# A change to a kernel

A Trainium2 kernel in raw Bass for eight cores. Each change is traced through the code before it is run; then its result is given, and at the end why.

## The inputs

From the reference program:

~~~python
D_MODEL = 1024
BATCH = 2
SEQ = 8192
DEPTH = 1
GRID_W = 64
HEAD_DIM = 64
ATTN_WIDTH = D_MODEL // 2
N_HEADS = ATTN_WIDTH // HEAD_DIM
N_KV_HEADS = max(1, N_HEADS // 4)
KV_WIDTH = N_KV_HEADS * HEAD_DIM
CONV_CH = D_MODEL - ATTN_WIDTH
CONV_GROUPS = 8
CONV_GROUP_DIM = CONV_CH // CONV_GROUPS
MIX_WIDTH = ATTN_WIDTH + CONV_CH
IN_COLS = ATTN_WIDTH + 2 * KV_WIDTH + 2 * CONV_CH
CONV_WIDTH = 31
FFN_CONV_WIDTH = 3
D_FF = (11 * D_MODEL // 4 + 127) // 128 * 128
ROPE_THETA = 10000.0
ROPE_FREQS = HEAD_DIM // 4
Q_BLOCK = 128
EPS = 1e-6
ALPHA = (2.0 * DEPTH) ** 0.25
BETA = (8.0 * DEPTH) ** -0.25
def setup_inputs(seed: int = 0) -> dict:
    key = jax.random.key(seed)
    ks = jax.random.split(key, 24)
    f32 = jnp.float32
    def nrm(k, shape, scale):
        return jax.random.normal(k, shape, f32) * scale
    def gain(k, shape):
        return 1.0 + 0.02 * jax.random.normal(k, shape, f32)
    x = jax.random.normal(ks[0], (BATCH, SEQ, D_MODEL), f32)
    c = jax.random.normal(ks[1], (BATCH, D_MODEL), f32)
    w_ada = nrm(ks[2], (DEPTH, D_MODEL, 6 * D_MODEL), 0.5 * D_MODEL ** -0.5)
    b_ada = nrm(ks[3], (DEPTH, 6 * D_MODEL), 0.01)
    col_scale = jnp.concatenate([jnp.ones((ATTN_WIDTH + KV_WIDTH,), f32),
                                 jnp.full((KV_WIDTH,), BETA, f32),
                                 jnp.ones((2 * CONV_CH,), f32)])
    w_in = nrm(ks[4], (DEPTH, D_MODEL, IN_COLS), D_MODEL ** -0.5) * col_scale
    q_norm_g = gain(ks[5], (DEPTH, HEAD_DIM))
    k_norm_g = gain(ks[6], (DEPTH, HEAD_DIM))
    conv_dw_w = nrm(ks[7], (DEPTH, CONV_WIDTH, CONV_CH), CONV_WIDTH ** -0.5)
    conv_dw_b = nrm(ks[8], (DEPTH, CONV_CH), 0.02)
    conv_ln_g = gain(ks[9], (DEPTH, CONV_CH))
    conv_ln_b = nrm(ks[10], (DEPTH, CONV_CH), 0.02)
    w_conv_pw2 = nrm(ks[11], (DEPTH, CONV_CH, CONV_CH), BETA * CONV_CH ** -0.5)
    attn_out_g = gain(ks[12], (DEPTH, N_HEADS, HEAD_DIM))
    conv_out_g = gain(ks[13], (DEPTH, CONV_GROUPS, CONV_GROUP_DIM))
    w_o = nrm(ks[14], (DEPTH, MIX_WIDTH, D_MODEL), BETA * MIX_WIDTH ** -0.5)
    ln1_g = gain(ks[15], (DEPTH, D_MODEL))
    ln1_b = nrm(ks[16], (DEPTH, D_MODEL), 0.02)
    w_up = nrm(ks[17], (DEPTH, D_MODEL, 2 * D_FF), D_MODEL ** -0.5)
    ffn_dw_w = nrm(ks[18], (DEPTH, FFN_CONV_WIDTH, 2 * D_FF), FFN_CONV_WIDTH ** -0.5)
    ffn_dw_b = nrm(ks[19], (DEPTH, 2 * D_FF), 0.02)
    w_down = nrm(ks[20], (DEPTH, D_FF, D_MODEL), BETA * D_FF ** -0.5)
    ln2_g = gain(ks[21], (DEPTH, D_MODEL))
    ln2_b = nrm(ks[22], (DEPTH, D_MODEL), 0.02)
    return {"x": x, "c": c, "w_ada": w_ada, "b_ada": b_ada, "w_in": w_in,
            "q_norm_g": q_norm_g, "k_norm_g": k_norm_g,
            "conv_dw_w": conv_dw_w, "conv_dw_b": conv_dw_b,
            "conv_ln_g": conv_ln_g, "conv_ln_b": conv_ln_b, "w_conv_pw2": w_conv_pw2,
            "attn_out_g": attn_out_g, "conv_out_g": conv_out_g, "w_o": w_o,
            "ln1_g": ln1_g, "ln1_b": ln1_b, "w_up": w_up,
            "ffn_dw_w": ffn_dw_w, "ffn_dw_b": ffn_dw_b, "w_down": w_down,
            "ln2_g": ln2_g, "ln2_b": ln2_b}
~~~

## The kernel

This version passes the check below. Parts that the changes do not touch are left out, as marked.

~~~python
# ... lines 1 to 4 stand in the diff
from concourse.bass_utils import run_bass_kernel_spmd
F32 = mybir.dt.float32
BF16 = mybir.dt.bfloat16
ALU = mybir.AluOpType
AF = mybir.ActivationFunctionType
AX = mybir.AxisListType
OUT = "out"
D = 1024
# ... lines 13 to 18 left out
NKT = SEQ // 128
NG = SEQ // 512
NQB = OWN // 128
HW = OWN + 32
ALPHA = 2.0 ** 0.25
# ... lines 24 to 26 left out
BATCHES = ((0, 8), (8, 15), (15, 22))
# ... lines 28 to 55 left out
OWNPOS = (1, 5, 9, 13)
# ... lines 57 to 71 left out
def number_uses():
    use = {}
    def put(*key):
        use[key] = len(use)
    for ph, c in CONV_ORDER:
# ... lines 77 to 87 left out
        elif ph == "B":
            for t in range(n + 1):
                if t < n:
                    put("zT", c, t)
                if t >= 1:
                    put("pw", c, t - 1)
        elif ph == "C":
            for t in range(n):
                put("cT", c, t)
    for w in (4, 0, 1, 2, 3):
        n = 1 if w == 4 else 4
# ... lines 99 to 106 stand in the diff
            put("uT", w, kp)
        if w == 4:
            put("upx")
            continue
        for u in range(44):
            put("up", w, u)
        for tp in range(2):
            for hf in range(2):
                put("dn", w, 2 * tp, hf)
                put("dn", w, 2 * tp + 1, hf)
    return use
USE = number_uses()
def build_program():
# ... lines 120 to 142 left out
    NA = 53120
    with contextlib.ExitStack() as st:
        arena_t = st.enter_context(nc.sbuf_tensor("arena", [128, NA], F32))
        ps = st.enter_context(nc.psum_tensor("ps", [128, 8, 512], F32))
        AR = Arena(arena_t[:, :], NA)
        table = {}
        def S(name):
            if name not in table:
                table[name] = st.enter_context(nc.semaphore(name))
            return table[name]
        def psb(b):
            return ps[:, b, :].bitcast(BF16)
        vecs = AR.alloc([NV], F32)
        mod = AR.alloc([64], F32)
# ... lines 157 to 197 left out
        gbc = arena_t[:, gate_end // 4:NA].rearrange("p (a b) -> p a b", a=2)
# ... lines 199 to 209 left out
        a_recx = AR.alloc([2], F32)
# ... lines 211 to 215 left out
        cbc = AR.alloc([3, 512], F32)
        hc = AR.alloc([5, 512], F32)
        th = AR.alloc([5, 512], F32)
# ... lines 219 to 222 left out
        mp = hsq.bitcast(BF16).rearrange("p (a b) -> p a b", a=2)
# ... lines 224 to 242 left out
        yb = [gflat[:, i * 1024:(i + 1) * 1024] for i in range(2)]
# ... lines 244 to 247 left out
        aTt = [AR.alloc([4, 128], BF16) for _ in range(2)]
        xr = [AR.alloc([1024], F32) for _ in range(2)]
        carry = AR.alloc([44, 2], F32)
# ... lines 251 to 305 left out
        UB, UPREV, last = {}, {}, [(-1, None)] * 3
# ... lines 307 to 311 left out
        TBANK = (0, 1, 7, 0)
# ... lines 313 to 328 left out
            return "pe_f", USE[("dn", w, 2 * (p // 2) + 1, p % 2)] + 1
        WO_TICKS = {w: 1 + 4 * (1 if w == 4 else 4) + 4 + 4 for w in range(5)}
# ... lines 331 to 342 stand in the diff
                if p >= 2:
                    e.wait_ge(S("xn_a"), NRM[p - 2])
# ... lines 345 to 364 left out
            for (dst, src) in ((gkq, gkq_d), (gbc, badag_d), (rke[0:32], ropee_d)):
                e.dma_start(out=dst, in_=src).then_inc(S("const_in"), 16)
# ... lines 367 to 374 left out
            e.dma_start(out=cbc, in_=cbc_d).then_inc(S("cbc_in"), 16)
# ... lines 376 to 404 left out
            def load_x(src, rows):
# ... lines 406 to 408 left out
                e.dma_start(out=xr[n % 2][0:rows, :], in_=src).then_inc(S(f"xr_in{n % 2}"), 16)
# ... lines 410 to 434 left out
            def job_dn(w):
                for p in range(4):
                    tp, hf = divmod(p, 2)
                    if hf == 0:
                        if p == 0:
                            e.wait_ge(S("x1_out0"), 16 * (3 + 2 * w))
                            e.wait_ge(S("x1_out1"), 16 * (2 + 2 * w))
# ... lines 442 to 458 left out
        def prog_pool(e):
# ... lines 460 to 475 left out
            def rope_pool(r):
# ... lines 477 to 482 left out
                kv = r_kg[b].rearrange("p u d -> p (u d)").rearrange("p (o i h f) -> p o i h f", o=O, h=2, f=16)
# ... lines 484 to 493 left out
                e.tensor_tensor(out=r_t1[b][:n], in0=r_t1[b][:n], in1=r_t2[b][:n], op=ALU.add).then_inc(S("rp_add"), 1)
# ... lines 495 to 508 left out
            def fold_one():
                i = fold[0]
                if i >= 30:
                    return
                e.wait_ge(S("stg_in"), 16 * (i + 1))
                if i == 0:
# ... lines 515 to 521 stand in the diff
                    e.tensor_scalar_mul(out=wo[:, i, :], in0=stg, scalar1=vcol(V_OG + i)).then_inc(S("fold"), 1)
                else:
                    if i >= 10:
                        e.wait_ge(S(f"wdn_st{i % 2}"), 16 * ((i - 8) // 2))
                    e.tensor_tensor(out=stb[i % 2], in0=stg, in1=gbc[:, 1, :], op=ALU.mult).then_inc(S("fold"), 1)
                fold[0] += 1
            def affine(c):
# ... lines 529 to 531 left out
                for t in range(conv_nt(c)):
                    i = 4 * c + t
                    row = 4 if c == 4 else t
                    e.wait_ge(S("cv_zn"), i + 1)
                    e.tensor_tensor(out=hc[:n, row, :], in0=hc[:n, row, :], in1=cbc[:n, 0, :], op=ALU.mult).then_inc(S("cv_g"), 1)
                    e.wait_ge(S("cv_g"), i + 1)
                    e.tensor_tensor(out=hc[:n, row, :], in0=hc[:n, row, :], in1=cbc[:n, 1, :], op=ALU.add).then_inc(S("cv_b"), 1)
# ... lines 539 to 564 left out
            def job_wo(w):
# ... lines 566 to 568 left out
                def tail(t):
# ... lines 570 to 574 left out
                    e.tensor_scalar(out=u2n[:rows, t, :], in0=x1b[i % 2][:rows, :], scalar1=fmv2[i % 2][:rows, 0:1], scalar2=frs2[i % 2][:rows, 0:1],
                                    op0=ALU.subtract, op1=ALU.mult).then_inc(S("u2n_rdy"), 1)
# ... lines 577 to 597 left out
            def stores(w, tp):
                for t in (2 * tp, 2 * tp + 1):
# ... lines 600 to 602 left out
                    e.dma_start(out=out_d[r0:r0 + 128, :], in_=yb[t % 2]).then_inc(S(f"out{t % 2}"), 16)
# ... lines 604 to 611 left out
        def prog_pe(e):
# ... lines 613 to 721 left out
            NITEM = NQB * NKT
            def qk(G):
                qb, kt = divmod(G, NKT)
                if G >= 2:
                    e.wait_ge(S("exp_rdy"), G - 1)
# ... lines 727 to 730 left out
            def att(G):
# ... lines 732 to 737 left out
                e.wait_ge(S("exp_rdy"), G + 1)
# ... lines 739 to 748 left out
            def window(w, ticks, job):
                done = 0
                for s in range(256):
                    att(256 * w + s)
                    while done < (s + 1) * ticks // 256:
# ... lines 754 to 764 stand in the diff
                c0 = 0 if c == 4 else 2 + 512 * c + 128 * t
                if i == 0:
# ... lines 767 to 770 left out
                bk = bank(u)
                for j in range(31):
                    mm = e.matmul(ps[:n, bk, i * 128:(i + 1) * 128], lhsT=Hp[:, i, c0 + j:c0 + j + n], rhs=dg[:, i, j, :], start=(j == 0), stop=(j == 30))
# ... lines 774 to 794 left out
            def conv_cT(c, t):
                u = USE[("cT", c, t)]
                n = 2 if c == 4 else 128
                row = 4 if c == 4 else t
# ... lines 799 to 872 left out
            def wo_aT(w, t):
                u = USE[("aT", w, t)]
                e.wait_ge(S("at_ao"), 4 * w + t + 1)
                bk = take(u)
                for i in range(4):
                    mm = e.transpose(psb(bk)[:, i * 128:(i + 1) * 128], ao[w % 2][:, t, i * 128:(i + 1) * 128], ident)
                mm.then_inc(S("pe_f"), 1)
            def wo_mm(w, t, hf, half):
# ... lines 881 to 886 left out
                c0 = 0 if w == 4 else 2 + 512 * w + 128 * t
                for k in range(4 * half, 4 * half + 4):
                    if k < 4:
                        lt = aTx[:, k, :] if w == 4 else aTt[t % 2][:, k, :]
                    else:
                        lt = cT[:, k - 4, c0:c0 + n]
                    mm = e.matmul(ps[:n, bank(u), :], lhsT=lt, rhs=wo[:, k, hf * 512:(hf + 1) * 512], start=(k == 0), stop=(k == 7))
                if half == 1:
                    mm.then_inc(S("pe_f"), 1)
            def job_wo(w):
# ... lines 897 to 899 left out
                if w < 4:
                    wo_aT(w, 0)
# ... lines 902 to 909 stand in the diff
                    yield
                for kp in range(4):
# ... lines 912 to 915 left out
                    for kk in range(2):
                        kc = 2 * kp + kk
                        for t in range(n):
                            mm = e.transpose(psb(bk)[:, kk * 512 + t * 128:kk * 512 + t * 128 + rows], u2n[:rows, t, kc * 128:(kc + 1) * 128], ident[:rows, :rows])
# ... lines 920 to 953 left out
            def job_dn(w):
                for p in range(4):
                    tp, hf = divmod(p, 2)
                    us = [USE[("dn", w, 2 * tp + k, hf)] for k in range(2)]
                    for i in range(11):
# ... lines 959 to 962 left out
                        for k in range(2):
# ... lines 964 to 971 left out
                            elif k == 1:
# ... lines 973 to 976 left out
            def ffn(w):
                if w == 0:
                    yield from job_wo(4)
                    yield from job_upx()
# ... lines 981 to 989 stand in the diff
            def mine(ins):
                ins.then_inc(S("dve_self"), 1)
# ... lines 992 to 1000 left out
            e.tensor_tensor(out=c_act, in0=vecs[:, V_C:V_C + 8], in1=c_tmp, op=ALU.mult).then_inc(S("c_rdy"), 1)
# ... lines 1002 to 1020 left out
            def offset(p):
# ... lines 1022 to 1026 left out
                e.scalar_tensor_tensor(out=nmr[b][:n, 0:k], in0=mv[b][:n, 0:k, 0], scalar=-1.0, in1=rstd[b][:n, 0:k], op0=ALU.mult, op1=ALU.mult).then_inc(S("st_nmr"), 1)
            def uT_evac(p):
# ... lines 1029 to 1031 left out
                for kk in range(2):
                    ev = e.tensor_scalar(out=uT(p)[:, 6 + kk, :n], in0=psb(TBANK[3])[:, kk * 512:kk * 512 + n], scalar1=mcol(M_SC1P + 6 + kk), scalar2=mcol(M_SH1 + 6 + kk),
# ... lines 1034 to 1036 left out
                ev.then_inc(S("ut_d"), 1)
            def rope_kg(r):
# ... lines 1039 to 1048 left out
                if t is None:
                    src = ps[:, 2, :].rearrange("p (t h d) -> p h t d", t=4, h=2)
                    dst = r_kg[b].rearrange("p (h t) d -> p h t d", h=2)
                    gain = gkq[:, 0, :].unsqueeze(1).unsqueeze(1).broadcast_to([128, 2, 4, 64])
                else:
                    src = ps[:n, 5, :].rearrange("p (u d) -> p u d", u=8)
                    dst = r_kg[b][:n]
                    gain = gkq[:n, 1, :].unsqueeze(1).broadcast_to([n, 8, 64])
                e.tensor_tensor(out=dst, in0=src, in1=gain, op=ALU.mult).then_inc(S("rp_kg"), 1)
            def rope_t1(r):
# ... lines 1059 to 1061 left out
                if t is None:
                    k = KVN[g]
                    C, O, I = rk[k % 2][:, 0, :], 2, 256
                    e.wait_ge(S(f"rk_in{k % 2}"), 16 * (k // 2 + 1))
                elif g == HALO:
                    C, O, I = rke[:n, 0, :], 8, 64
                else:
                    C, O, I = rkq[:, 0, t * 64:(t + 1) * 64], 8, 64
# ... lines 1070 to 1074 left out
                e.tensor_tensor(out=t1[:n].rearrange("p (o i) -> p o i", o=O), in0=r_kg[b][:n].rearrange("p u d -> p (u d)").rearrange("p (o i) -> p o i", o=O),
                                in1=C.unsqueeze(1).broadcast_to([n, O, I]), op=ALU.mult).then_inc(S("rp_t1"), 1)
            def rope_ms(r):
# ... lines 1078 to 1080 left out
                e.tensor_reduce(out=r_ms[r % 2][:n], in_=r_sq[r % 2][:n], axis=AX.X, op=ALU.add).then_inc(S("rp_ms"), 1)
            def rope_out(r):
# ... lines 1083 to 1088 left out
                dst = r_out[r % 3][:n].rearrange("p (t h d) -> p h t d", t=4, h=2)
                e.tensor_tensor(out=dst, in0=r_t1[b][:n].rearrange("p (h t) d -> p h t d", h=2),
                                in1=r_ms[b][:n].rearrange("p (h t) -> p h t", h=2).unsqueeze(3).broadcast_to([n, 2, 4, 64]), op=ALU.mult).then_inc(S("rp_out"), 1)
            def glu(q, i):
# ... lines 1093 to 1104 left out
                else:
                    c0 = 17 + 512 * OWNPOS.index(q)
                    e.scalar_tensor_tensor(out=Hp[:, i, c0:c0 + 512], in0=tg[u % 2], scalar=1.0, in1=pa, op0=ALU.add, op1=ALU.mult).then_inc(S("glu_h"), 1)
# ... lines 1108 to 1114 left out
            e.tensor_scalar_add(out=mod[:, M_SC1P:M_SC1P + 8], in0=mod[:, M_SC1:M_SC1 + 8], scalar1=1.0).then_inc(S("mod1_rdy"), 1)
# ... lines 1116 to 1154 left out
            for i in range(4):
                for j in range(31):
                    dd = e.tensor_scalar_mul(out=dg[:, i, j, :], in0=ident, scalar1=vcol(V_DW + 31 * i + j))
                dd.then_inc(S("dg_rdy"), 1)
            def att_norm(qb):
# ... lines 1160 to 1166 left out
                for kv in range(2):
                    e.tensor_tensor(out=a_on[:, 4 * kv:4 * kv + 4, :], in0=po[:, kv, :, 0:64],
                                    in1=a_rec[:, 4 * kv:4 * kv + 4].unsqueeze(2).broadcast_to([128, 4, 64]), op=ALU.mult).then_inc(S("at_on"), 1)
# ... lines 1170 to 1172 left out
                e.tensor_reduce(out=a_ms, in_=a_sq, axis=AX.X, op=ALU.add).then_inc(S("at_ms"), 1)
            def att_out(qb):
                w, t = divmod(qb, 4)
                e.wait_ge(S("at_rs"), qb + 1)
                e.tensor_tensor(out=ao[w % 2][:, t, :].rearrange("p (u d) -> p u d", u=8), in0=a_on, in1=a_ms.unsqueeze(2).broadcast_to([128, 8, 64]),
                                op=ALU.mult).then_inc(S("at_ao"), 1)
            def window(w, ticks, job):
                done = 0
                for s in range(256):
                    qb, k = divmod(256 * w + s, NKT)
                    if k == 63:
                        att_norm(qb)
                    if k == 5 and qb >= 1:
                        att_out(qb - 1)
                    while done < (s + 1) * ticks // 256:
                        next(job)
                        done += 1
            def filled(u):
                e.wait_ge(S("pe_f"), u + 1)
            def conv_evac(c, t):
                i = 4 * c + t
                u = USE[("cv", c, t)]
# ... lines 1195 to 1202 stand in the diff
                e.wait_ge(S("cv_mv"), i + 1)
            def conv_zn(c):
                n = 2 if c == 4 else 128
                e.wait_ge(S("cv_rs"), c + 1)
                for t in range(conv_nt(c)):
                    row = 4 if c == 4 else t
                    e.tensor_scalar(out=hc[:n, row, :], in0=hc[:n, row, :], scalar1=cmv[:n, row, 0:1], scalar2=crs[:n, row:row + 1],
                                    op0=ALU.subtract, op1=ALU.mult).then_inc(S("cv_zn"), 1)
            def conv_z(c):
                n = 2 if c == 4 else 128
                for t in range(conv_nt(c)):
                    row = 4 if c == 4 else t
                    e.wait_ge(S("cv_th"), 4 * c + t + 1)
                    dst = zbx if c == 4 else zb[:, t, :]
                    e.scalar_tensor_tensor(out=dst[:n], in0=th[:n, row, :], scalar=1.0, in1=hc[:n, row, :], op0=ALU.add, op1=ALU.mult).then_inc(S("cv_z"), 1)
                e.wait_ge(S("cv_z"), 4 * c + conv_nt(c))
            def conv_hp(c, t):
                u = USE[("pw", c, t)]
# ... lines 1221 to 1228 stand in the diff
                row = 4 if c == 4 else t
                e.tensor_tensor(out=hsq[:n], in0=th[:n, row, :], in1=th[:n, row, :], op=ALU.mult).then_inc(S("cv_sq"), 1)
                e.wait_ge(S("cv_sq"), i + 1)
                e.tensor_reduce(out=hms[:n, row, :], in_=hsq[:n].rearrange("p (u d) -> p u d", u=8), axis=AX.X, op=ALU.add).then_inc(S("cv_ms"), 1)
                e.wait_ge(S("cv_ms"), i + 1)
            def conv_out(c):
                n = 2 if c == 4 else 128
                e.wait_ge(S("cv_r2"), c + 1)
                for t in range(conv_nt(c)):
                    row = 4 if c == 4 else t
                    e.tensor_tensor(out=cb[:n, row, :].rearrange("p (u d) -> p u d", u=8), in0=th[:n, row, :].rearrange("p (u d) -> p u d", u=8),
                                    in1=hms[:n, row, :].unsqueeze(2).broadcast_to([n, 8, 64]), op=ALU.mult).then_inc(S("cv_out"), 1)
                e.wait_ge(S("cv_out"), 4 * c + conv_nt(c))
            on8 = a_onx[0:8, 0:2, :]
            def mini_norm():
                for kv in range(2):
                    u = USE[("miniV", kv)]
# ... lines 1246 to 1253 stand in the diff
            def mini_out():
                e.wait_ge(S("mini_rs"), 1)
                for d in range(2):
                    mm = e.tensor_tensor(out=mini[0:8, :, d, :], in0=on8, in1=a_msx[0:8, 0:2].unsqueeze(2).broadcast_to([8, 2, 64]), op=ALU.mult)
                    mm.then_inc(S("mini_ao"), 1)
            def mini_evac():
                u = USE[("miniW", 0)]
                filled(u)
                for kv in range(2):
                    for hh in range(2):
                        hp = slice(64 * hh, 64 * hh + 64)
                        src = psb(bank(u))[hp, 8 * kv:8 * kv + 8].rearrange("p (jj hh q) -> p hh jj q", jj=2, hh=2)
# ... lines 1266 to 1284 stand in the diff
                mine(e.tensor_scalar_mul(out=cbc[:, 0:2, :], in0=cbc[:, 0:2, :], scalar1=0.5))
                wait_mine()
# ... lines 1287 to 1317 left out
            def ln1_half(w, t, hf):
# ... lines 1319 to 1321 left out
                X = 0 if w == 4 else 1 + 8 * w + t
                hs = slice(hf * 512, (hf + 1) * 512)
                filled(u)
                if hf == 0:
# ... lines 1326 to 1333 stand in the diff
                    return
                bs.then_inc(S("xr_free"), 1)
                wait_mine()
                e.wait_ge(S("xr_free"), X + 1)
                e.bn_aggr(out=fmv[i % 2][:n], in_=f6[:n]).then_inc(S("ln_mv1"), 1)
                e.wait_ge(S("ln_mv1"), i + 1)
            def ln1_out(w, t):
# ... lines 1341 to 1351 left out
                e.scalar_tensor_tensor(out=x1b[i % 2][:n], in0=y, scalar=frs[i % 2][:n], in1=lnbc[:n, 1, :], op0=ALU.mult, op1=ALU.add).then_inc(S("x1_rdy"), 1)
# ... lines 1353 to 1358 left out
            def uT_evac(w, kp):
# ... lines 1360 to 1362 left out
                for kk in range(2):
                    kc = 2 * kp + kk
                    dd = e.tensor_scalar(out=u2T[:, kc, :n], in0=psb(bank(u))[:, kk * 512:kk * 512 + n], scalar1=mcol(M_SC2P + kc), scalar2=mcol(M_SH2 + kc),
# ... lines 1366 to 1372 stand in the diff
                for t in range(n + 1):
                    for q in range(4):
# ... lines 1375 to 1385 left out
            def job_upx():
                for n in range(43):
# ... lines 1388 to 1395 stand in the diff
            def edges():
                w0 = vecs[:, V_FW:V_FW + 44]
                w1 = vecs[:, V_FW + 44:V_FW + 88]
                mine(e.tensor_tensor(out=edge[:, :, 0], in0=carry[:, :, 0], in1=w0, op=ALU.mult))
                mine(e.tensor_tensor(out=edge[:, :, 1], in0=carry[:, :, 1], in1=w1, op=ALU.mult))
                wait_mine()
                mine(e.tensor_tensor(out=edge[:, :, 0], in0=edge[:, :, 0], in1=edge[:, :, 1], op=ALU.add))
                wait_mine()
                mine(e.tensor_tensor(out=edge[:, :, 1], in0=carry[:, :, 1], in1=w0, op=ALU.mult))
                wait_mine()
            def conv3(w, n):
# ... lines 1407 to 1410 left out
                pp = ps[:, bank(u), :]
                a = gates[:, cc - lo, :] if is_gate else vb[cc % 2]
                w0, w1, w2 = (vcol(V_FW + j * 44 + ch) for j in range(3))
                filled(u)
                if w < 3:
                    mine(e.tensor_copy(out=carry[:, ch, :], in_=pp[:, 510:512]))
                    mine(e.tensor_scalar(out=a, in0=pp, scalar1=w2, scalar2=vcol(V_FB + ch), op0=ALU.mult, op1=ALU.add))
                    wait_mine()
                else:
                    e.wait_ge(S("tap2"), n + 1)
                    mine(e.tensor_scalar(out=a[:, 511:512], in0=pp[:, 511:512], scalar1=fw2m[:, ch:ch + 1], scalar2=vcol(V_FB + ch), op0=ALU.mult, op1=ALU.add))
# ... lines 1422 to 1435 stand in the diff
            def job_up(w):
                for n in range(44):
                    yield
                    if n == 0:
                        e.wait_ge(S("x1_out0"), 16 * (3 + 2 * w))
                        e.wait_ge(S("x1_out1"), 16 * (2 + 2 * w))
# ... lines 1442 to 1446 left out
            def dn_half(w, t, hf):
                u = USE[("dn", w, t, hf)]
                o = 4 * w + t
                X = 1 + 8 * w + 4 + t
                hs = slice(hf * 512, (hf + 1) * 512)
                filled(u)
                if hf == 0:
# ... lines 1454 to 1461 stand in the diff
                        if k == 0:
                            mine(bs)
                    bs.then_inc(S("xr_free"), 1)
                    wait_mine()
                    e.wait_ge(S("xr_free"), X + 1)
                    e.bn_aggr(out=fmv[t % 2], in_=f6).then_inc(S("ln_mv3"), 1)
                    e.wait_ge(S("ln_mv3"), o + 1)
            def ln2_out(w, t):
# ... lines 1470 to 1474 left out
                e.scalar_tensor_tensor(out=y, in0=y, scalar=frs[t % 2], in1=lnbc[:, 3, :], op0=ALU.mult, op1=ALU.add).then_inc(S("y2_rdy"), 1)
# ... lines 1476 to 1491 left out
            def ffn(w):
                if w == 0:
                    yield from job_wo(4)
                    yield from job_upx()
# ... lines 1496 to 1505 stand in the diff
            def mine(ins):
                ins.then_inc(S("act_self"), 1)
# ... lines 1508 to 1510 left out
            def rsqrt(ap_in, ap_out, n, scale):
                mine(e.activation(out=ap_out, in_=ap_in, func=AF.Ln, scale=scale, bias=eps_col[:n]))
                wait_mine()
                return e.activation(out=ap_out, in_=ap_out, func=AF.Exp, scale=-0.5)
            e.wait_ge(S("vecs_in"), 16)
            e.activation(out=c_tmp, in_=vecs[:, V_C:V_C + 8], func=AF.Exp, scale=-1.0).then_inc(S("c_exp"), 1)
# ... lines 1517 to 1520 left out
            def normalise(p):
# ... lines 1522 to 1526 left out
                for t in range(g_tiles(p)):
                    e.activation(out=xn[b][:n, t, :], in_=xs[b][:n, t, :], func=AF.Identity, scale=rstd[b][:n, t:t + 1], bias=nmr[b][:n, t:t + 1]).then_inc(S("xn_a"), 1)
            def st_evac(p, kps):
                n = 32 if p == HALO else 512
                for kp in kps:
# ... lines 1532 to 1534 left out
                    for kk in range(2):
                        kc = 2 * kp + kk
                        ev = e.activation(out=uT(p)[:, kc, :n], in_=psb(TBANK[kp])[:, kk * 512:kk * 512 + n], func=AF.Identity, scale=mcol(M_SC1P + kc), bias=mcol(M_SH1 + kc))
                        if kk == 0:
                            mine(ev)
                    ev.then_inc(S("ut_a"), 1)
            def st_v(p):
# ... lines 1542 to 1545 left out
                e.activation(out=Vx[:, k0:k0 + 4, :, 0:64], in_=ps[:, 3, :].rearrange("p (t h d) -> p t h d", t=4, h=2), func=AF.Identity).then_inc(S("v_cp"), 1)
            def rope_sq(r):
# ... lines 1548 to 1552 left out
                if t is None:
                    src = ps[:, 2, :].rearrange("p (t h d) -> p h t d", t=4, h=2)
                    dst = r_sq[r % 2].rearrange("p (h t) d -> p h t d", h=2)
                else:
                    src = ps[:n, 5, :].rearrange("p (u d) -> p u d", u=8)
                    dst = r_sq[r % 2][:n]
                e.activation(out=dst, in_=src, func=AF.Square).then_inc(S("rp_sq"), 1)
# ... lines 1560 to 1563 left out
            def rope_ev(r):
# ... lines 1565 to 1567 left out
                if t is None:
                    e.activation(out=kT[:, 512 * TOK[p]:512 * (TOK[p] + 1)], in_=src, func=AF.Identity).then_inc(S("kt_ev"), 1)
                elif p != HALO:
                    e.activation(out=qT[:, 4 * OWNPOS.index(p) + t, :], in_=src, func=AF.Identity).then_inc(S("kt_ev"), 1)
                else:
                    e.activation(out=qTe, in_=src.rearrange("p (j n) -> p j n", j=4)[:, :, 15:17], func=AF.Identity).then_inc(S("kt_ev"), 1)
            def glu_t(q, i):
# ... lines 1575 to 1579 left out
                e.activation(out=tg[u % 2][:, :n], in_=ps[:, GBANK[(q, i)][1], :n], func=AF.Tanh, scale=0.5).then_inc(S("glu_t"), 1)
# ... lines 1581 to 1615 left out
            NITEM = NQB * NKT
            def exp(G):
# ... lines 1618 to 1620 left out
                e.activation(out=P[G % NP], in_=ps[:, 2 * (G % 2):2 * (G % 2) + 2, :], func=AF.Exp, scale=0.125).then_inc(S("exp_rdy"), 1)
# ... lines 1622 to 1624 left out
            def window(w, ticks, job):
                done = 0
                for s in range(256):
                    G = 256 * w + s
                    if G + LEAD < NITEM:
                        exp(G + LEAD)
                    qb, k = divmod(G, NKT)
                    if k == 3 and qb >= 1:
                        att_rs(qb - 1)
                    while done < (s + 1) * ticks // 256:
                        next(job)
                        done += 1
            def filled(u):
# ... lines 1638 to 1650 stand in the diff
            def job_conv():
                for ph, c in CONV_ORDER:
                    n = 2 if c == 4 else 128
                    nt = conv_nt(c)
                    r0 = 4 if c == 4 else 0
                    for k in range(conv_ticks(ph, c)):
                        if ph == "F" and k < 2:
                            flush_ev(NRU - 1 + k)
                        elif ph == "S" and k % 2 == 1:
# ... lines 1660 to 1662 left out
                        if ph == "A" and c >= 1 and k == 1 or ph == "Z":
                            cc = c if ph == "Z" else c - 1
                            m = 2 if cc == 4 else 128
                            for t in range(conv_nt(cc)):
                                row = 4 if cc == 4 else t
                                e.wait_ge(S("cv_b"), 4 * cc + t + 1)
                                e.activation(out=th[:m, row, :], in_=hc[:m, row, :], func=AF.Tanh).then_inc(S("cv_th"), 1)
# ... lines 1670 to 1680 left out
                        if ph == "C":
                            c0 = 0 if c == 4 else 2 + 512 * c + 128 * k
# ... lines 1683 to 1686 left out
            window(0, CONV_TICKS, job_conv())
            stage_end(e, "act", 2)
            def uT_evac(w, kp):
                u = USE[("uT", w, kp)]
                n = 2 if w == 4 else 512
                filled(u)
                for kk in range(2):
                    kc = 2 * kp + kk
# ... lines 1695 to 1701 stand in the diff
                base = 0 if w == 4 else 1 + 4 * w
                if w < 4:
                    evac_T(USE[("aT", w, 0)], aTt[0], 128)
# ... lines 1705 to 1712 stand in the diff
                            if i >= 2:
                                e.wait_ge(S("x1_rdy"), i - 1)
                            rsqrt(fmv[i % 2][:rows, 1:2], frs[i % 2][:rows], rows, 1.0).then_inc(S("ln_r1"), 1)
# ... lines 1716 to 1729 left out
            def job_up(w):
                for n in range(44):
                    ch, b, is_gate = UNITS[n]
                    yield
                    if w == 3:
                        u = USE[("up", w, n)]
                        filled(u)
                        cc = ch % NFC
                        if is_gate:
                            dst = gates[:, cc - BATCHES[b][0], :]
                            if b >= 1:
                                e.wait_ge(S("gt_rdy"), NFC * w + BATCHES[b][0])
                        else:
                            dst = vb[cc % 2]
                            if cc >= 2:
                                e.wait_ge(S("gt_rdy"), NFC * w + cc - 1)
                        e.activation(out=dst, in_=ps[:, bank(u), :], func=AF.Identity, scale=vcol(V_FW + 88 + ch), bias=vcol(V_FB + ch)).then_inc(S("tap2"), 1)
# ... lines 1747 to 1768 left out
            def ffn(w):
                if w == 0:
                    yield from job_wo(4)
                    yield from idle(44)
# ... lines 1773 to 1782 stand in the diff
            def _(e):
                prog_sp(e)
            @block.tensor
            def _(e):
                prog_pe(e)
            @block.vector
            def _(e):
                prog_dve(e)
            @block.scalar
            def _(e):
                prog_act(e)
            @block.gpsimd
            def _(e):
# ... lines 1796 to 1806 left out
    S = np.concatenate([-np.sin(ang_r), np.sin(ang_r), -np.sin(ang_c), np.sin(ang_c)], axis=1).astype(np.float32)
# ... lines 1808 to 1876 left out
~~~

## The check

Each version is built for the chip and then run in the instruction-level simulator with its race detector on. The run must end, and the outputs must be finite and agree with the reference within bounds. A version can fail by a data race, a semaphore race, a deadlock, NaN or inf, wrong values, a read of memory that it has not written, or a refusal by the build. The simulator fills memory that was never written with NaN and refuses most reads of bytes that still belong to an earlier tile.

## Change 1, to the kernel above

~~~diff
--- before.py
+++ after.py
@@ -1,4 +1,5 @@
 import contextlib
+import itertools
 import numpy as np
 import concourse.bass as bass
 import concourse.mybir as mybir
@@ -99,8 +100,10 @@
         if w < 4:
             put("aT", w, 0)
         for t in range(n):
-            if t + 1 < n:
+            if t + 1 < n and (w, t) != (3, 2):
                 put("aT", w, t + 1)
+            if (w, t) == (3, 3):
+                put("aT", w, t)
             put("wo", w, t, 0)
             put("wo", w, t, 1)
         for kp in range(4):
@@ -331,12 +334,19 @@
         UP_TICKS = 88
         DN_TICKS = 44 + 4
         GAP = 3
+        EARLY = 1 + 4 * 3
         def ffn_ticks(w):
             n = WO_TICKS[w] + UP_TICKS + GAP + DN_TICKS
             return n + (WO_TICKS[4] + 44 if w == 0 else 0)
         CONV_TICKS = sum(conv_ticks(ph, c) for ph, c in CONV_ORDER)
+        TAIL0 = USE[("aT", 3, 3)]
+        TAILB = (6 + TAIL0 % 2, 7 - TAIL0 % 2, 0, 1, 2, 3)
         def bank(u):
-            return 6 + u % 2
+            return 6 + u % 2 if u < TAIL0 else TAILB[(u - TAIL0) % 6]
+        def bank_sem(u):
+            return f"bk{u % 2}" if u < TAIL0 else f"tb{(u - TAIL0) % 6}"
+        def bank_count(u):
+            return u // 2 + 1 if u < TAIL0 else (u - TAIL0) // 6 + 1
         def prog_sp(e):
             e.dma_start(out=vecs, in_=vecs_d).then_inc(S("vecs_in"), 16)
             def load_x(p):
@@ -515,7 +525,7 @@
                     e.wait_ge(S("pe_f"), USE[("md", 7)] + 1)
                     for h in range(4):
                         u = USE[("md", h)]
-                        e.wait_ge(S(f"bk{u % 2}"), u // 2 + 1)
+                        e.wait_ge(S(bank_sem(u)), bank_count(u))
                 if i < 8:
                     e.tensor_tensor(out=stg, in0=stg, in1=gbc[:, 0, :], op=ALU.mult).then_inc(S("fold_a"), 1)
                     e.wait_ge(S("fold_a"), i + 1)
@@ -754,11 +764,16 @@
                         next(job)
                         done += 1
             def take(u):
-                if u >= 2:
-                    e.wait_ge(S(f"bk{u % 2}"), u // 2)
+                if u < TAIL0 + 2:
+                    if u >= 2:
+                        e.wait_ge(S(bank_sem(u - 2)), bank_count(u - 2))
+                elif u < TAIL0 + 6:
+                    e.wait_ge(S("exp_rdy"), NITEM)
+                else:
+                    e.wait_ge(S(bank_sem(u - 6)), bank_count(u - 6))
                 return bank(u)
             def evacuated(u):
-                e.wait_ge(S(f"bk{u % 2}"), u // 2 + 1)
+                e.wait_ge(S(bank_sem(u)), bank_count(u))
             def conv_chunk(c, t, i):
                 u = USE[("cv", c, t)]
                 n = 2 if c == 4 else 128
@@ -902,8 +917,10 @@
                 yield
                 for t in range(n):
                     for q in range(4):
-                        if q == 0 and t + 1 < n:
+                        if q == 0 and t + 1 < n and (w, t) != (3, 2):
                             wo_aT(w, t + 1)
+                        if q == 0 and (w, t) == (3, 3):
+                            wo_aT(w, t)
                         wo_mm(w, t, q // 2, q % 2)
                         yield
                 for q in range(4):
@@ -981,9 +998,11 @@
                 yield from job_wo(w)
                 yield from job_up(w)
                 yield from job_dn(w)
-            for w in range(1, 4):
+            for w in range(1, 3):
                 window(w, ffn_ticks(w - 1), ffn(w - 1))
-            for _ in ffn(3):
+            last = ffn(3)
+            window(3, ffn_ticks(2) + EARLY, itertools.chain(ffn(2), itertools.islice(last, EARLY)))
+            for _ in last:
                 pass
         def prog_dve(e):
             own_n = [0]
@@ -1195,8 +1214,8 @@
                 n = 2 if c == 4 else 128
                 row = 4 if c == 4 else t
                 filled(u)
-                e.scalar_tensor_tensor(out=hc[:n, row, :], in0=ps[:n, bank(u), :], scalar=0.5, in1=cbc[:n, 2, :], op0=ALU.mult, op1=ALU.add).then_inc(S(f"bk{u % 2}"), 1)
-                e.wait_ge(S(f"bk{u % 2}"), u // 2 + 1)
+                e.scalar_tensor_tensor(out=hc[:n, row, :], in0=ps[:n, bank(u), :], scalar=0.5, in1=cbc[:n, 2, :], op0=ALU.mult, op1=ALU.add).then_inc(S(bank_sem(u)), 1)
+                e.wait_ge(S(bank_sem(u)), bank_count(u))
                 mine(e.bn_stats(out=c6[:n], in_=hc[:n, row, :]))
                 wait_mine()
                 e.bn_aggr(out=cmv[:n, row, :], in_=c6[:n]).then_inc(S("cv_mv"), 1)
@@ -1221,8 +1240,8 @@
                 n = 2 if c == 4 else 128
                 row = 4 if c == 4 else t
                 filled(u)
-                e.tensor_copy(out=th[:n, row, :], in_=ps[:n, bank(u), :]).then_inc(S(f"bk{u % 2}"), 1)
-                e.wait_ge(S(f"bk{u % 2}"), u // 2 + 1)
+                e.tensor_copy(out=th[:n, row, :], in_=ps[:n, bank(u), :]).then_inc(S(bank_sem(u)), 1)
+                e.wait_ge(S(bank_sem(u)), bank_count(u))
             def conv_ms(c, t):
                 i = 4 * c + t
                 n = 2 if c == 4 else 128
@@ -1246,8 +1265,8 @@
                     filled(u)
                     mine(e.reciprocal(out=a_recx[0:8, kv:kv + 1], in_=ps[0:8, bank(u), 64:65]))
                     wait_mine()
-                    e.tensor_scalar_mul(out=on8[:, kv, :], in0=ps[0:8, bank(u), 0:64], scalar1=a_recx[0:8, kv:kv + 1]).then_inc(S(f"bk{u % 2}"), 1)
-                    e.wait_ge(S(f"bk{u % 2}"), u // 2 + 1)
+                    e.tensor_scalar_mul(out=on8[:, kv, :], in0=ps[0:8, bank(u), 0:64], scalar1=a_recx[0:8, kv:kv + 1]).then_inc(S(bank_sem(u)), 1)
+                    e.wait_ge(S(bank_sem(u)), bank_count(u))
                 mine(e.tensor_tensor(out=a_sqx[0:8, 0:2, :], in0=on8, in1=on8, op=ALU.mult))
                 wait_mine()
                 e.tensor_reduce(out=a_msx[0:8, 0:2], in_=a_sqx[0:8, 0:2, :], axis=AX.X, op=ALU.add).then_inc(S("mini_ms"), 1)
@@ -1266,19 +1285,19 @@
                         dd = e.tensor_copy(out=aTx[hp, 2 * kv:2 * kv + 2, :], in_=src[:, hh, :, :])
                         if (kv, hh) != (1, 1):
                             mine(dd)
-                dd.then_inc(S(f"bk{u % 2}"), 1)
+                dd.then_inc(S(bank_sem(u)), 1)
             def mod_late(h):
                 u = USE[("md", h)]
                 part, hf = MOD_LATE[h // 2], h % 2
                 filled(u)
                 if h < 4:
                     k, hs = h // 2, slice(hf * 512, (hf + 1) * 512)
-                    e.tensor_tensor(out=gbc[:, k, hs], in0=ps[:, bank(u), :], in1=gbc[:, k, hs], op=ALU.add).then_inc(S(f"bk{u % 2}"), 1)
+                    e.tensor_tensor(out=gbc[:, k, hs], in0=ps[:, bank(u), :], in1=gbc[:, k, hs], op=ALU.add).then_inc(S(bank_sem(u)), 1)
                     return
                 c0 = 8 * part + 4 * hf
-                e.tensor_tensor(out=mod[:, c0:c0 + 4], in0=ps[:, bank(u), 0:4], in1=vecs[:, V_BADA + c0:V_BADA + c0 + 4], op=ALU.add).then_inc(S(f"bk{u % 2}"), 1)
+                e.tensor_tensor(out=mod[:, c0:c0 + 4], in0=ps[:, bank(u), 0:4], in1=vecs[:, V_BADA + c0:V_BADA + c0 + 4], op=ALU.add).then_inc(S(bank_sem(u)), 1)
                 if part == 4:
-                    e.wait_ge(S(f"bk{u % 2}"), u // 2 + 1)
+                    e.wait_ge(S(bank_sem(u)), bank_count(u))
                     mine(e.tensor_scalar_add(out=mod[:, M_SC2P + 4 * hf:M_SC2P + 4 * hf + 4], in0=mod[:, c0:c0 + 4], scalar1=1.0))
             def job_conv():
                 e.wait_ge(S("cbc_in"), 16)
@@ -1326,8 +1345,8 @@
                     e.wait_ge(S(f"xr_in{X % 2}"), 16 * (X // 2 + 1))
                     if w in (1, 2, 3) and t < 2:
                         e.wait_ge(S(f"out{i % 2}"), 16 * 2 * w)
-                e.scalar_tensor_tensor(out=yb[i % 2][:n, hs], in0=xr[X % 2][:n, hs], scalar=ALPHA, in1=ps[:n, bank(u), :], op0=ALU.mult, op1=ALU.add).then_inc(S(f"bk{u % 2}"), 1)
-                e.wait_ge(S(f"bk{u % 2}"), u // 2 + 1)
+                e.scalar_tensor_tensor(out=yb[i % 2][:n, hs], in0=xr[X % 2][:n, hs], scalar=ALPHA, in1=ps[:n, bank(u), :], op0=ALU.mult, op1=ALU.add).then_inc(S(bank_sem(u)), 1)
+                e.wait_ge(S(bank_sem(u)), bank_count(u))
                 bs = e.bn_stats(out=f6[:n, hf, :], in_=yb[i % 2][:n, hs])
                 if hf == 0:
                     mine(bs)
@@ -1366,7 +1385,7 @@
                                          op0=ALU.mult, op1=ALU.add)
                     if kk == 0:
                         mine(dd)
-                dd.then_inc(S(f"bk{u % 2}"), 1)
+                dd.then_inc(S(bank_sem(u)), 1)
             def job_wo(w):
                 n = 1 if w == 4 else 4
                 yield
@@ -1388,8 +1407,8 @@
                     yield
                 u = USE[("upx",)]
                 filled(u)
-                e.tensor_copy(out=carry.rearrange("p a b -> p (a b)"), in_=ps[:, bank(u), 0:88]).then_inc(S(f"bk{u % 2}"), 1)
-                e.wait_ge(S(f"bk{u % 2}"), u // 2 + 1)
+                e.tensor_copy(out=carry.rearrange("p a b -> p (a b)"), in_=ps[:, bank(u), 0:88]).then_inc(S(bank_sem(u)), 1)
+                e.wait_ge(S(bank_sem(u)), bank_count(u))
                 mine(e.tensor_scalar_mul(out=carry[:, :, 0], in0=carry[:, :, 0], scalar1=vcol(V_ML)))
                 wait_mine()
                 yield
@@ -1422,14 +1441,14 @@
                     wait_mine()
                 mine(e.scalar_tensor_tensor(out=a[:, 1:512], in0=pp[:, 0:511], scalar=w1, in1=a[:, 1:512], op0=ALU.mult, op1=ALU.add))
                 wait_mine()
-                e.scalar_tensor_tensor(out=a[:, 2:512], in0=pp[:, 0:510], scalar=w0, in1=a[:, 2:512], op0=ALU.mult, op1=ALU.add).then_inc(S(f"bk{u % 2}"), 1)
+                e.scalar_tensor_tensor(out=a[:, 2:512], in0=pp[:, 0:510], scalar=w0, in1=a[:, 2:512], op0=ALU.mult, op1=ALU.add).then_inc(S(bank_sem(u)), 1)
                 ed = e.tensor_tensor(out=a[:, 0:2], in0=a[:, 0:2], in1=edge[:, ch, :], op=ALU.add)
                 if is_gate:
                     ed.then_inc(S("cv3"), 1)
                     return
                 mine(ed)
                 wait_mine()
-                e.wait_ge(S(f"bk{u % 2}"), u // 2 + 1)
+                e.wait_ge(S(bank_sem(u)), bank_count(u))
                 e.wait_ge(S("gelu_rdy"), 3 * w + b + 1)
                 e.tensor_tensor(out=GT[:, cc, :], in0=a, in1=gates[:, cc - lo, :], op=ALU.mult).then_inc(S("gt_rdy"), 1)
                 e.wait_ge(S("gt_rdy"), NFC * w + cc + 1)
@@ -1454,8 +1473,8 @@
                     e.wait_ge(S(f"xr_in{X % 2}"), 16 * (X // 2 + 1))
                     if t >= 2:
                         e.wait_ge(S(f"out{t % 2}"), 16 * (2 * w + 1))
-                e.scalar_tensor_tensor(out=yb[t % 2][:, hs], in0=xr[X % 2][:, hs], scalar=ALPHA, in1=ps[:, bank(u), :], op0=ALU.mult, op1=ALU.add).then_inc(S(f"bk{u % 2}"), 1)
-                e.wait_ge(S(f"bk{u % 2}"), u // 2 + 1)
+                e.scalar_tensor_tensor(out=yb[t % 2][:, hs], in0=xr[X % 2][:, hs], scalar=ALPHA, in1=ps[:, bank(u), :], op0=ALU.mult, op1=ALU.add).then_inc(S(bank_sem(u)), 1)
+                e.wait_ge(S(bank_sem(u)), bank_count(u))
                 if hf == 1:
                     for k in range(2):
                         bs = e.bn_stats(out=f6[:, k, :], in_=yb[t % 2][:, k * 512:(k + 1) * 512])
@@ -1496,10 +1515,12 @@
                 yield from job_wo(w)
                 yield from job_up(w)
                 yield from job_dn(w)
-            for w in range(1, 4):
+            for w in range(1, 3):
                 window(w, ffn_ticks(w - 1), ffn(w - 1))
+            last = ffn(3)
+            window(3, ffn_ticks(2) + EARLY, itertools.chain(ffn(2), itertools.islice(last, EARLY)))
             att_out(NQB - 1)
-            for _ in ffn(3):
+            for _ in last:
                 pass
         def prog_act(e):
             own_n = [0]
@@ -1638,13 +1659,13 @@
                 e.wait_ge(S("pe_f"), u + 1)
             def evac_T(u, dst, n):
                 filled(u)
-                e.activation(out=dst, in_=psb(bank(u))[:, 0:512].rearrange("p (i n) -> p i n", i=4)[:, :, :n], func=AF.Identity).then_inc(S(f"bk{u % 2}"), 1)
+                e.activation(out=dst, in_=psb(bank(u))[:, 0:512].rearrange("p (i n) -> p i n", i=4)[:, :, :n], func=AF.Identity).then_inc(S(bank_sem(u)), 1)
             def mini_exp(kv):
                 u = USE[("miniS", kv)]
                 filled(u)
                 if kv == 0:
                     e.wait_ge(S("dg_rdy"), 4)
-                e.activation(out=mp[:, kv, :], in_=ps[:, bank(u), :], func=AF.Exp, scale=0.125).then_inc(S(f"bk{u % 2}"), 1)
+                e.activation(out=mp[:, kv, :], in_=ps[:, bank(u), :], func=AF.Exp, scale=0.125).then_inc(S(bank_sem(u)), 1)
             def mini_rs():
                 e.wait_ge(S("mini_ms"), 1)
                 rsqrt(a_msx[0:8, 0:2], a_msx[0:8, 0:2], 8, 1.0 / 64.0).then_inc(S("mini_rs"), 1)
@@ -1695,7 +1716,7 @@
                     ev = e.activation(out=u2T[:, kc, :n], in_=psb(bank(u))[:, kk * 512:kk * 512 + n], func=AF.Identity, scale=mcol(M_SC2P + kc), bias=mcol(M_SH2 + kc))
                     if kk == 0:
                         mine(ev)
-                ev.then_inc(S(f"bk{u % 2}"), 1)
+                ev.then_inc(S(bank_sem(u)), 1)
             def job_wo(w):
                 n = 1 if w == 4 else 4
                 rows = 2 if w == 4 else 128
@@ -1705,8 +1726,10 @@
                 yield
                 for t in range(n + 1):
                     for q in range(4):
-                        if q == 0 and t + 1 < n and w < 4:
+                        if q == 0 and t + 1 < n and w < 4 and (w, t) != (3, 2):
                             evac_T(USE[("aT", w, t + 1)], aTt[(t + 1) % 2], 128)
+                        if q == 0 and (w, t) == (3, 3):
+                            evac_T(USE[("aT", w, t)], aTt[t % 2], 128)
                         if q == 3 and t < n:
                             i = base + t
                             e.wait_ge(S("ln_mv1"), i + 1)
@@ -1773,10 +1796,12 @@
                 yield from job_wo(w)
                 yield from job_up(w)
                 yield from job_dn(w)
-            for w in range(1, 4):
+            for w in range(1, 3):
                 window(w, ffn_ticks(w - 1), ffn(w - 1))
+            last = ffn(3)
+            window(3, ffn_ticks(2) + EARLY, itertools.chain(ffn(2), itertools.islice(last, EARLY)))
             att_rs(NQB - 1)
-            for _ in ffn(3):
+            for _ in last:
                 pass
         with nc.Block() as block:
             @block.sync
~~~

### Trace

1. Hunks in order.
   - `import itertools` is added.
   - `number_uses`: `aT(3,3)` moves from before `wo(3,2,0)` to before `wo(3,3,0)`.
   - `EARLY`=13, `TAIL0`, `TAILB`, `bank`, `bank_sem`, `bank_count`: PSUM banks 0-3, 6, 7 and new semaphores tb0..tb5.
   - Pool `fold_one`: its wait is renamed.
   - PE `take` and `evacuated`: three cases, one of them on `exp_rdy`.
   - PE `job_wo`: `wo_aT(3,3)` moves to t=3.
   - PE tail: window 3 takes ffn(2) plus 13 ticks of ffn(3).
   - DVE: every printed `bk` increment and self-wait is renamed, and the tail is like PE's with `att_out(15)` between.
   - ACT: `evac_T`, `mini_exp` and `uT_evac` are renamed, the `aT(3,3)` evacuation moves, and the tail has `att_rs(15)` between.

2. Does the numbering still match PE's issue order? `filled(u)` waits `pe_f` >= u+1, so the two must agree. Numbering for w=3 gives aT0; aT1, wo00, wo01; aT2, wo10, wo11; wo20, wo21; aT3, wo30, wo31. PE issues aT0 before the first yield, aT1 at t=0, aT2 at t=1, nothing at t=2, and at t=3 `wo_aT(w, t)` before `wo_mm`. For w<3 both conditions reduce to the old form, and w=4 has n=1. The orders agree.

3. Bank map. TAIL0 is aT(3,3). `6 + TAIL0 % 2` is its old bank and `7 - TAIL0 % 2` is the old bank of TAIL0+1, so indices 0 and 1 continue the alternation.
   - u=TAIL0 waits on the bk count of wo(3,2,0), and TAIL0+1 on that of wo(3,2,1). In both cases u-2 < TAIL0, so the old name with count (u-2)//2+1 is right.
   - TAIL0+2..5 take banks 0,1,2,3 and wait `exp_rdy` >= NITEM.
   - TAIL0+6 (bank index 0 again) waits tb0 >= 1, and TAIL0+12 waits tb0 >= 2.

4. Are banks 0-3 free at `exp_rdy` = NITEM? Scores are read as `ps[:, 2 * (G % 2):2 * (G % 2) + 2, :]`, banks 0-3, and each exp increments once on completion. The count 1024 means all those reads are finished. PE's own score writes precede the exps. Output accumulation `po` is read by `att_norm` only; its definition is left out, but scores and the alternating pair occupy 0-3 and 6-7. The first user is wo(3,3,1) in bank 0, with `start=(k == 0)`. The Trainium skill's PSUM page says such a first matmul clears the bank's bits over the quadrants written, so stale scores do not add in.

5. Who increments each tb?
   - Use offset 0 is aT3 (ACT `evac_T`); 1 and 2 are wo30 and wo31 (DVE `ln1_half`).
   - Offsets 3..6 are uT kp 0..3 (a `uT_evac`, on DVE or ACT).
   - Offsets 7..50 are the 44 up units (DVE `conv3`), and 51..58 the eight dn units.
   - Every evacuator prints `bank_sem(u)`.
   - tb0's first increment is ACT's aT3 and its second is uT kp 3. That second fill comes after `take` waited tb0 >= 1, so the increments are ordered through PE even across engines.
   - The self-wait `bank_count(u)` = (u-TAIL0)//6+1 can be met only by that use's own increment, since the next fill needs it.
   No semaphore race is visible.

6. Does PE running six uses ahead remove an order that the two banks gave? For w=3, ACT reads the bank into gates or vb and increments tap2, and DVE `conv3` waits `tap2` >= n+1 before its own read. The release is on `scalar=w0 ... .then_inc(S(bank_sem(u)), 1)`, after both readers; the earlier DVE reads are separated by `wait_mine`. So PE cannot refill under ACT, and ACT and DVE take one bank in turn. SBUF writes into vb and gates remain gated by `gt_rdy`. As far as the bank rotation alone goes, PE's dn may now start before the last up units are evacuated; its operand GT is finished by `gt_rdy`, which the old bank release never covered (that increment precedes the GT multiply), so PE must wait on it separately. Those PE lines are left out.

7. Lookahead of aTt: aT(3,3) goes to aTt[1], last read by wo(3,1,*). `evac_T` waits `pe_f` for aT3, after those matmuls in PE order. The skill's TensorE page says matmuls start and complete in program order. `wo_mm(3,3)` then needs the evacuation; its wait is in left-out lines, and the renamed `evacuated` covers TAIL0 as tb0 >= 1.

8. Window arithmetic. WO_TICKS[2] = 1+16+4+4 = 25, so ffn_ticks(2) = 25+88+3+48 = 164, and with EARLY it is 177. Step s has run (s+1)*177//256 ticks: s=0 gives 0, s=128 gives 89, s=237 gives 164, s=238 gives 165, s=254 gives 176, s=255 gives 177. The first early tick falls at s=238. `next` is called 177 times on a chain of ffn(2) and 13 items; fewer than 164 items would already have stopped windows 1 and 2. The remainder of `last` continues in the `for`, since islice does not consume beyond 13.

9. Are the early inputs there? aT(3,0) waits at_ao >= 13, aT(3,1) 14, aT(3,2) 15. `att_out(14)` is at qb=15, k=5, which is s=197, before s=238. aT(3,3) needs 16, which is issued only after the window; that is why it was moved. PE's last early tick is t=2, q=3, ending wo(3,2,1).

10. Is there a cycle at the window's end? PE s=255: `att(1023)`, then tick 177. DVE s=255: `att_norm(15)`, waiting on PE attention, then tick 177, then `att_out(15)` waiting at_rs >= 16. ACT: tick 177, then `att_rs(15)`. ACT at t=2, q=3 waits `ln_mv1` for tile 2, which DVE produces in `ln1_half(3,2,1)`. If DVE called that only in t=3, q=0 (tick 178), DVE would sit in `att_out(15)` and ACT in tick 177, a deadlock. The DVE loop body is left out. PE ends hf=1 at q=3 and ACT's rsqrt sits at q==3, both pointing to the DVE half being at q==3 of the same t, inside tick 177. With that, the order is PE tick 177, DVE `ln1_half`, ACT rsqrt, `att_rs`, `att_out`, PE `wo_aT(3,3)`: no cycle. For `if i >= 2` at t=2, ACT needs tile 0's `ln1_out`, due in an earlier row.

11. Other waits met early: `ln1_half` for w=3 waits out >= 96, meaning two stores per parity for each of w=0,1,2. The last of those depend on `ln2_out` of ffn(2), already issued by DVE earlier in the chain. yb and u2n are reused in the same generator order as before; SP and Pool are not paced by windows.

12. Names. `last` becomes local in prog_pe, prog_dve and prog_act; build_program also has `last`, set beside UB and UPREV as a per-slot tracker. A hidden use inside those programs would break, but that tracker looks like scratch for building UPREV. `bank_sem` is defined before the programs run. Six extra semaphores join an unseen total against the 256 on the core, of which some are reserved.

13. Weighing. Nothing printed fails. Left uncertain are the end-of-window handshake (step 10), which would be a deadlock, and the semaphore total. The riskiest new access is PE's fill of banks 0-3 by uses TAIL0+2..5, closed by `e.wait_ge(S("exp_rdy"), NITEM)`. The forecast is that the version passes, with deadlock as the likeliest alternative.

Verdict before the run: it passes the check (chance of passing: 79 in 100).

### Result

The version failed with a data race.

~~~text
RaceCondition: Single-core race (core 0)
WRITE(arena) without proper synchronization with prior op READ(arena) that updates x1_out0 to 144, but this WRITE only waited on x1_out0 >= 128. The prior op is SDMA packets on SWDGE queue 0 (qPoolDynamic) engines 0,1,2,3,4,5,6,7,8,9,10,11,12,13,14,15 (#47 on engine 0).
Prior Instruction I-31865 :  PL DMACopy out=[dt.float32@x1_s_set+1968128:[[1024, 128], [1, 1024]]] in=[dt.float32@arena_set+48576:[[53120, 128], [1, 1024]]] queue=qPoolDynamic mode=Copy oob_is_err=True cce_op=AluOpType.bypass single_packet=False ant_dge_precooked=False  update:S[x1_out0]+=16
Current Instruction I-31171 : ACT Activation out=[dt.float32@arena_set+48576:[[53120, 128], [1, 512]]] in=[dt.float32@ps_set+1536:[[4096, 128], [1, 512]], dt.float32@arena_set+90:[[53120, 128], [1, 1]], dt.float32@arena_set+222:[[53120, 128], [1, 1]], 0] func=ActivationFunctionType.Identity  update:S[tap2]++1
~~~

## Trying a fix

The read is Pool's store of an x1 tile, x1_out0's ninth (144 = 16 * 9). The write is ACT's `tap2` activation into the same arena bytes, which likely are gates sharing space with x1b. Its source, ps+1536, is bank 3: offset 11 from TAIL0, up unit 4. DVE waits 144 at n == 0 of `job_up`, but ACT has no such wait. With two banks unit 4 was filled only after DVE had released unit 2, past that wait. The change's `take` makes unit 4 wait for offset 5, a `uT` evacuation before it; 128 is likely an earlier x1b reuse. Units 0 to 5 all escape. ACT can wait for both x1_out counts before unit 0, which keeps the six banks. From unit 6 on, the releases follow DVE's wait.

~~~diff
--- before.py
+++ after.py
@@ -1756,4 +1756,7 @@
                     yield
                     if w == 3:
+                        if n == 0:
+                            e.wait_ge(S("x1_out0"), 16 * (3 + 2 * w))
+                            e.wait_ge(S("x1_out1"), 16 * (2 + 2 * w))
                         u = USE[("up", w, n)]
                         filled(u)
~~~

ACT waits x1_out0 >= 144 and x1_out1 >= 128 before its first gate write, so all x1 stores have read their tiles. DVE already waits the same counts, and the stores need nothing from ACT's up units, so no cycle is expected. No semaphore or space is added. The remaining risk is another order that only the two-bank release gave, in the up or down units not yet reached; it appears small. Chance of passing: 84 in 100.

The patched version passed the check.

The run confirms that ACT's missing order on the x1 stores was the only fault the check met; the patched version was not run on a chip. The patch cures it and keeps six banks and early ticks. It gives up ACT's overlap of units 0 to 5 with the last x1 stores, whichever bytes each writes. That the stores need nothing from ACT's up units was read past left-out Pool lines. The `x1_out1` wait was not tested alone. The message shows only that unit 4 needed the `x1_out0` count, so the run does not show that both counts are needed before unit 0: with two banks the releases ordered ACT behind DVE's wait only from unit 2 on, and that version passed.

## Why change 1 failed

The deciding rule is the Trainium skill's DMA page: only a DMA's full completion count says that its data has landed, so a compute engine that writes over the source bytes of a store is safe once it has that count itself or an order behind an engine that has waited for it.

Before the change ACT had that order without a wait of its own. DVE waits at its unit 0, and each fill needed the release of the unit two before. From unit 2 on, that carried DVE's wait through PE to ACT. A chip without the order could store overwritten x1 data.

The trace in hindsight. Step 6 asked the right question, whether running six uses ahead removes an order that two banks gave, and closed it falsely: "SBUF writes into vb and gates remain gated by `gt_rdy`". The printed waits apply only under `if b >= 1:` and `if cc >= 2:`, so the first batch of gates and the first two `vb` writes have no `gt_rdy` wait of their own on ACT.

DVE's `job_up` prints `e.wait_ge(S("x1_out0"), 16 * (3 + 2 * w))` at `n == 0`, before it writes `gates`, which suggests that `gates` shares bytes with the x1 tiles. Recounting the fill condition for units 0 to 5 would have shown that nothing tied ACT to that wait.

Step 13 placed the remaining doubt on a deadlock and a semaphore total, and neither stopped the patched version. It also named PE's fill of banks 0-3 as the riskiest new access, but the message reports no PSUM fault: the access that failed is ACT's SBUF write that follows such a fill.

To carry over. When a change deepens a PSUM bank rotation, recount for each engine that writes SBUF after `filled` which waits it used to inherit from another engine through the bank release, and check that it still has them for the first units of the deeper rotation.
